# A change to a kernel

A Trainium2 kernel in raw Bass. Each change is traced through the code before it is run; then its result is given, and at the end why.

## The inputs

From the reference program:

~~~python
D_MODEL = 2048
BATCH = 1
SEQ = 256
DEPTH = 1
HEAD_DIM = 64
ATTN_WIDTH = D_MODEL // 2
N_Q_HEADS = ATTN_WIDTH // HEAD_DIM
N_KV_HEADS = N_Q_HEADS // 4
GQA_GROUP = N_Q_HEADS // N_KV_HEADS
N_BRANCH = 3
CMP_LEN = 32
CMP_STRIDE = 16
CMP_OVERLAP = CMP_LEN // CMP_STRIDE
SLC_LEN = 64
SLC_TOPK = 16
WINDOW = 512
Q_BLOCK = 64
CONV_CHANNELS = D_MODEL - ATTN_WIDTH
CONV_TAPS = 31
D_MIX = ATTN_WIDTH + CONV_CHANNELS
D_FF = ((8 * D_MODEL // 3 + 255) // 256) * 256
FFN_CONV_TAPS = 3
N_BUCKETS = 32
MAX_DISTANCE = 128
NORM_EPS = 1e-6
NEG_INF = -1e30
Q_COLS = ATTN_WIDTH
KV_COLS = N_BRANCH * 2 * N_KV_HEADS * HEAD_DIM
GATE_COLS = N_BRANCH * N_Q_HEADS
CONV_IN_COLS = 2 * CONV_CHANNELS
IN_COLS = Q_COLS + KV_COLS + GATE_COLS + CONV_IN_COLS
CHUNK = 64
Q_BLOCK_2 = 128
EPS = 1e-6
NEG_INF_2 = -1e30
MLA_HEADS = 16
MLA_Q_RANK = 768
MLA_KV_RANK = 512
MLA_NOPE = 128
MLA_ROPE = 64
MLA_V = 128
MLA_QK = MLA_NOPE + MLA_ROPE
ROPE_THETA = 10000.0
DIFF_HEADS = 8
def setup_inputs(seed=0):
    out = dict(first_inputs(seed))
    for name, value in second_inputs(seed + 1).items():
        if name != "x":
            out[name + "_2"] = value
    return out
def setup_inputs(seed=0):
    import zlib
    import numpy as np
    out = dict(_drawn_inputs(seed))
    spreads = {}
    factors = {'mix_norm_g': 3.949,
     'conv_b': 4.287,
     'conv_ln_g': 4.081,
     'conv_ln_b': 8.0,
     'ffn_norm_g': 3.248,
     'ffn_conv_b': 6.289,
     'attn_norm_g_2': 3.416,
     'b_gate_2': 21.687,
     'q_norm_g_2': 8.0,
     'kv_norm_g_2': 8.0,
     'lambda_k2_2': 4.734,
     'diff_norm_g_2': 24.047,
     'ffn_norm_g_2': 11.922,
     'final_norm_g_2': 21.855}
    for name, (base, spread) in spreads.items():
        noise = np.random.default_rng([zlib.crc32(name.encode()), seed]).standard_normal(out[name].shape)
        drawn = base * np.exp(spread * noise) if base else spread * noise
        out[name] = __import__('jax').numpy.asarray(drawn.astype(out[name].dtype))
    for name, factor in factors.items():
        out[name] = (out[name] * factor).astype(out[name].dtype)
    return out
~~~

## The kernel

This version passes the check below. Parts that the changes do not touch are left out, as marked.

~~~python
import math
from contextlib import ExitStack
import numpy as np
import concourse.bass as bass
from concourse import mybir
T = 256
D = 2048
P = 128
KT = D // P
QB = T // P
HD = 64
NQ, NKV = 16, 4
GRP = NQ // NKV
NBR = 3
CLEN, CSTR = 32, 16
NCMP = T // CSTR - 1
NCMP0 = (P - CLEN) // CSTR + 1
TAPS = 31
CCH = 1024
CT = CCH // P
KV0 = NQ * HD
GATE0 = KV0 + NBR * 2 * NKV * HD
CONV0 = GATE0 + NBR * NQ
# ... lines 24 to 41 left out
GC = 256
# ... lines 43 to 65 left out
PHASES = [("conv", 32, 1, 16), ("kv", 24, 1, 12), ("gates", 2, 1, 1), ("q", 16, 1, 8), ("w_out_conv", 16, 1, 16),
# ... lines 67 to 89 left out
NSA_SEG = ((784, 784 + NCMP0), (512, 640), (640, 768), (768, 768 + NCMP), (0, 256), (256, 512))
# ... lines 91 to 103 left out
    before = sum(transfers(ph, k) for k in range(j + 1) if slot_of(ph, k)[0] == s)
# ... lines 105 to 107 left out
        self.eng, self.sem, self.at, self.k, self.i, self.per = eng, sem, 0, 0, None, 0
# ... lines 109 to 159 left out
def program(nc, A, cst_d, out):
# ... lines 161 to 165 left out
    with ctx:
# ... lines 167 to 169 left out
        def sem(name):
            if name not in sems:
                sems[name] = ctx.enter_context(nc.semaphore(name))
            return sems[name]
# ... lines 174 to 179 left out
        hp = sb("hp", [P, KT, 2 * T], f32r)
# ... lines 181 to 189 left out
        banks = ctx.enter_context(nc.psum_tensor("banks", [P, 8, 512], f32))
        bias_d = nc.dram_tensor("bias_by_distance", (NQ, 3 * P), f32, kind="Internal").ap()
# ... lines 192 to 212 left out
        qT = area(W0, KT // 2, T)
# ... lines 214 to 216 left out
        biasT = area(z, NQ, T); z += NQ * T
        kvT = area(z, NBR, 2, 2, T); kvflat = area(z, 4 * NBR, T); z += 4 * NBR * T
# ... lines 219 to 224 left out
        gtok = area(z, QB, NBR * NQ); z += QB * NBR * NQ
        pos_rows = area(z, 2, 2, HD); z += T
        w2 = area(z, 2, HD); z += 2 * HD
        hid = area(z, 2, 2, 32); z += 2 * 2 * 32
        g_sb = area(z, T); z += T
        assert z <= 15700, z
        S = [spare(800 * a, 800) for a in range(3)]
# ... lines 232 to 289 left out
        bias_win = yp_f[:, 0:NQ * T].rearrange("p (h n) -> p h n", n=T)
        w1k, w1v = (yp_f[:, (NQ + 8 * kv) * T:(NQ + 8 * kv + 8) * T].rearrange("p (l n) -> p l n", n=HD) for kv in range(2))
# ... lines 292 to 299 left out
        def unit_words(ph, j):
            if ph == "mla" and j < 2:
                return 3 * 384
            return 3 * GC if ph in ("down1_2", "down2_2") else 4 * GC
        FIRST = {n: m for (n, *_), (m, *_) in zip(PHASES, PHASES[1:])}
        @block.sync
        def _(sp):
            sp.dma_start(x_tok, A["x"][0].rearrange("(b p) d -> p b d", p=P)).then_inc(loaded["x"], 16)
            sp.dma_start(cst[:], cst_d).then_inc(loaded["cst"], 16)
            def unit(ph, i, j, parts):
                s, r = slot_of(ph, j)
                sp.wait_ge(lo_ready[s], i * (UPS[ph] // R) + (r + 1))
                for dst, src in parts:
                    sp.dma_start(dst(s), src).then_inc(raw_ready[s], 16)
            def view(k, n, a=0, b=None):
                return lambda s, k0=0, k1=None: w_raw[:, s, 0:k * n].rearrange("p (k n) -> p k n", n=n)[:, k0:k1, a:b]
            def halves(ph, i, j, w, kt0, k, col, n=GC):
                v = view(k, n)
                h = k // 2 if k > 1 else 1
                unit(ph, i, j, [(lambda s: v(s, 0, h), rows(w, kt0, h, ds(col, n))),
                                (lambda s: v(s, h, k), rows(w, kt0 + h, k - h, ds(col, n)))])
            def gemm(ph, w, k0, ktiles, col0):
                ku = ktiles // 4
                with sp.Fori(0, STEPS[ph]) as i:
                    for g in range(2):
                        col = sp.snap(i * (2 * GC) + (col0 + g * GC))
# ... lines 326 to 328 left out
            for t in range(CT):
                for u in range(4):
                    unit("conv", 0, 4 * t + u, [(lambda s, h=h: w_raw[:, s, 0:4 * GC].rearrange(
                        "p (k n) -> p k n", n=GC)[:, :, h * P:(h + 1) * P],
                        rows(w_in, 4 * u, 4, ds(CONV0 + h * CCH + t * P, P))) for h in range(2)])
                if t == 0:
                    for half in range(2):
                        lo, hi_ = half * HD, (half + 1) * HD
                        for kv, w1 in enumerate((w1k, w1v)):
                            sp.dma_start(w1[lo:hi_], A["cmp_w1"][0, kv].rearrange("(l d) j -> d l j", d=HD)).then_inc(loaded["cmp"], 16)
                            sp.dma_start(pos_rows[0:CLEN, kv, half, :], A["cmp_pos"][0, kv]).then_inc(loaded["cmp"], 16)
                            sp.dma_start(w2[lo:hi_, kv, :], A["cmp_w2"][0, kv]).then_inc(loaded["cmp"], 16)
            for g in range(6):
                for u in range(4):
                    halves("kv", 0, 4 * g + u, w_in, 4 * u, 4, KV0 + g * GC)
            for u in range(2):
                halves("gates", 0, u, w_in, 8 * u, 8, GATE0, P)
            for g in range(4):
                for u in range(4):
                    unit("q", 0, 4 * g + u, [(lambda s, par=par, c=c: w_raw[:, s, 0:4 * GC].rearrange(
                        "p (k c a d) -> p k c a d", k=4, c=2, a=2)[:, :, c, par, :],
                        rows(w_in, 4 * u, 4, ds(g // 2 * 2 * GC + par * GC + g % 2 * P + c * HD, HD)))
                        for par in range(2) for c in range(2)])
            w_o = A["w_out"][0]
            for n in range(KT):
                halves("w_out_conv", 0, n, w_o, CT, CT, n * P, P)
            with sp.Fori(0, STEPS["w_out"]) as i:
                for g in range(2):
                    col = sp.snap(i * (2 * GC) + g * GC)
                    for u in range(2):
                        src = w_o[512 * u:512 * u + 512].rearrange("(a g d) n -> a d g n", a=2, g=GRP)
                        unit("w_out", i, 2 * g + u, [(lambda s, a=a: w_raw[a * HD:(a + 1) * HD, s, 0:4 * GC].rearrange(
                            "p (k n) -> p k n", n=GC), src[a][:, :, ds(col, GC)]) for a in range(2)])
            def ffn(blk, wa, ca0, wg, cg0, wd):
                for p, (t0, n) in enumerate(PARTS):
                    ph = f"up{blk}_{p}"
                    with sp.Fori(0, STEPS[ph]) as i:
                        for g, (w, c) in enumerate(((wa, ca0), (wg, cg0))):
                            col = sp.snap(i * GC + (c + t0 * P))
# ... lines 368 to 373 left out
            for u in range(4):
                halves("latent_last", 0, u, w2_in, 4 * u, 4, 4 * GC)
            for u in range(2):
                unit("kpe", 0, u, [(lambda s, h=h: w_raw[:, s, 0:8 * P].rearrange(
                    "p (k n) -> p k n", n=P)[:, :, h * ROPE:(h + 1) * ROPE],
                    rows(w2_in, 8 * u, 8, slice(KPE0, DQ0))) for h in range(2)])
            w_uq = A["w_uq_2"][0]
            with sp.Fori(0, STEPS["mla"]) as i:
                h0 = [sp.snap(i * (2 * MQK) + h * MQK) for h in range(2)]
                r0 = [sp.snap(i * (2 * MQK) + (h * MQK + NOPE)) for h in range(2)]
                ckv = [sp.snap(i * 512 + GC * u) for u in range(2)]
                cg = sp.snap(i * GC + BG0)
                for u in range(2):
# ... lines 387 to 392 left out
                    unit("mla", i, u, parts)
# ... lines 394 to 398 left out
            with sp.Fori(0, STEPS["diff"]) as i:
                cols = [sp.snap(i * GC + c) for c in (DQ0, DK0, DV0, BG0 + D)]
# ... lines 401 to 412 left out
        def _(act):
# ... lines 414 to 416 left out
            act.dma_start(small[0:NBKT, 0:NQ], A["rel_bias"]).then_inc(loaded["bias_rows"], 16)
# ... lines 418 to 468 left out
            def norm(between):
                root(ROOT[0])
                between()
                for b in range(4):
                    act.wait_ge(sem("normed"), b + 1)
                    nc.scalar.activation(hp[:, 4 * b:4 * b + 4, 0:T], nrm[:, 4 * b:4 * b + 4, :], ACT.Copy)\
# ... lines 475 to 481 left out
            def finished(ph, p):
# ... lines 483 to 485 left out
                for t in range(2 * p, 2 * p + 2):
                    if k == 3:
                        nc.scalar.activation(sq_g[:, t, :], x[:, t, :], ACT.Square, scale=vcol("final_norm_g", t)).then_inc(sem("squares_g"), 1)
                    dst = nrm[:, t, :] if k == 5 else (yp if k == 4 else hp)[:, t, 0:T]
# ... lines 490 to 500 left out
            def his(ph, i, j0, j1):
                for j in range(j0, j1):
                    hi(ph, i, j)
            x_squares("x_transposed", 1)
            his("conv", 0, 0, 3)
            norm(lambda: hi("conv", 0, 3))
            def glu_sigmoid(t):
                act.wait_ge(chunk_out, C0["conv"] + 2 * t + 2 + LEAD)
                nc.scalar.activation(banks[:, 6, 0:T], glu[:, t % 2, 1, :], ACT.Sigmoid).then_inc(sem("glu_sigmoid"), 1)
            for t in range(CT):
                ph, j = ("conv", 4 * t + 4) if t + 1 < CT else ("kv", 0)
                his(ph, 0, j, j + 2)
                if t:
                    glu_sigmoid(t - 1)
# ... lines 515 to 524 stand in the diff
            nc.scalar.activation(gtok, gtok, ACT.Sigmoid).then_inc(sem("gates_sigmoid"), 1)
            act.wait_ge(sem("conv_centred"), 1)
            nc.scalar.activation(conv_sq, conv_y, ACT.Square).then_inc(sem("conv_squares"), 1)
            his("q", 0, 8, 12)
            root(ROOT["conv"], nv_conv)
            his("q", 0, 12, 16)
            act.wait_ge(sem("conv_affine"), 1)
            nc.scalar.activation(conv_sq, conv_y, ACT.Sigmoid).then_inc(sem("conv_sigmoid"), 1)
            def exps(h):
                act.wait_ge(sem("nsa_max"), h + 1)
                e, m, l = S[h % 3 if h > 1 else 3 + h], m_nsa[h % 3], l_nsa[h % 3]
                for j, (lo, hi_) in enumerate(NSA_SEG):
                    ins = nc.scalar.activation(e[:, lo:hi_], e[:, lo:hi_], ACT.Exp, bias=m[:, j:j + 1], scale=-1.0,
                                               accum_out=l[:, j:j + 1])
                ins.then_inc(sem("nsa_exp"), 1)
            def turned(h):
                act.wait_ge(sem("nsa_turned"), h + 1)
                late, early = NSA_BANK[h % 3], NSA_BANK[h % 3] + 1
                nc.scalar.activation(ptA[h % 2], banks[:, late, :], ACT.Copy)
                nc.scalar.activation(ptB[h % 2][:, 0:256], banks[:, early, 0:256], ACT.Copy)
                nc.scalar.activation(ptB[h % 2][0:NCMP, 256:512], banks[0:NCMP, early, 256:512], ACT.Copy).then_inc(sem("nsa_pt"), 1)
            def y_hi(n):
                act.wait_ge(sem("nsa_pv"), n + 1)
                nc.scalar.activation(yp[:, n, 0:T], banks[:, 1, 0:T], ACT.Copy).then_inc(sem("nsa_hi"), 1)
            def next_hi(n):
                if n < 12:
                    hi("w_out_conv", 0, n + 4)
                else:
# ... lines 553 to 568 stand in the diff
                if n == 0:
                    next_hi(0)
                next_hi(2 * n + 1)
            y_hi(NQ // 2 - 1)
            closing("w_out")
            tiny_root(ROOT[1], tiny(0), tiny(1))
            def ffn(blk):
                for p, (t0, n) in enumerate(PARTS):
                    up = f"up{blk}_{p}"
                    done = (blk - 1) * FT // 2 + t0 // 2
                    def gate(i):
                        act.wait_ge(sem("ffn_gate"), i + (done + 1))
                        nc.scalar.activation(sg, cg, ACT.Sigmoid).then_inc(sem("ffn_sigmoid"), 1)
# ... lines 582 to 584 left out
                    else:
# ... lines 586 to 593 left out
                        def conv_step(i, last):
# ... lines 595 to 597 left out
                            his(ph, nxt, 0, 4)
# ... lines 599 to 608 left out
                        his(up, 0, 4, 7)
# ... lines 610 to 649 left out
            def mla(i, last):
                ph, nxt = ("mla_proj", 0) if last else ("mla", i + 1)
                his("mla", i, 5, 8)
                soft2("mla", None, i)
                his(ph, nxt, 0, 3)
                gate_sigmoid("mla", i, 0, merged)
                his(ph, nxt, 3, 4 if last else 5)
# ... lines 657 to 663 left out
            def diff(i, last):
                ph, nxt = ("diff_proj", 0) if last else ("diff", i + 1)
                his("diff", i, 7, 13)
                soft2("diff", DSCALE, i)
                his("diff", i, 13, 16)
                his(ph, nxt, 0, 2)
                act.wait_ge(sem("o_out"), i + 1)
                nc.scalar.activation(o_sq, o_sb, ACT.Square).then_inc(sem("o_squares"), 1)
                his(ph, nxt, 2, 4)
                root(i + ROOT["heads"])
                if not last:
                    his(ph, nxt, 4, 5)
# ... lines 676 to 678 left out
                if not last:
                    his(ph, nxt, 5, 7)
            his("diff", 0, 4, 7)
# ... lines 682 to 696 left out
        def _(pool):
# ... lines 698 to 700 left out
            pool.dma_start(bias_d, bias_row[0:NQ, :]).then_inc(sem("bias_stored"), 16)
            pool.wait_ge(sem("bias_stored"), 16)
            pool.dma_start(bias_win, bass.AP(bias_d.tensor, 0, [[1, P], [3 * P, NQ], [1, T]])).then_inc(loaded["bias"], 16)
            for ph in ("conv", "kv", "gates", "q"):
# ... lines 705 to 718 left out
        def _(dve):
# ... lines 720 to 728 left out
            def lows(ph, i, j0, j1):
                for j in range(j0, j1):
                    lo(ph, i, j)
            def first(ph):
                lows(ph, 0, 0, min(4, UPS[ph]))
            def used(ph, i, j):
                dve.wait_ge(unit_used, i * UPS[ph] + (U0[ph] + j + LEAD))
            def take(dst, b, rows=P):
                v.tensor_reduce(dst, pair(b)[0:rows], X, ALU.add).then_inc(chunk_out, 1)
# ... lines 738 to 745 left out
            def stream(ph, out_a, out_b, work=None, pre_next=True, low=0):
                def step(i, last, j0=4):
                    lows(ph, i, j0, UPS[ph])
                    used(ph, i, UPS[ph] // 2)
                    out_a(i)
                    if not last:
                        lows(ph, i + 1, 0, 4)
                    elif pre_next:
                        first(FIRST[ph])
                    used(ph, i, UPS[ph])
# ... lines 756 to 761 left out
            def finished(ph, t):
                k = CLOSING[ph]
                h = (yp if k == 4 else hp)[:, t, :]
# ... lines 765 to 767 left out
            def closing(ph):
                split = CLOSING[ph] != 5
                for i in range(STEPS[ph]):
                    nxt = (ph, i + 1) if i + 1 < STEPS[ph] else (FIRST.get(ph), 0)
                    lows(ph, i, 4, UPS[ph])
# ... lines 773 to 775 left out
                    used(ph, i, UPS[ph] // 2)
                    residual(0)(i)
                    if nxt[0]:
                        lows(*nxt, 0, 3)
# ... lines 780 to 782 left out
                    used(ph, i, UPS[ph])
                    residual(2)(i)
                    if nxt[0]:
                        lows(*nxt, 3, 4)
# ... lines 787 to 799 left out
            def spread(k, ph):
# ... lines 801 to 813 left out
                lows(ph, 0, 4, 6)
# ... lines 815 to 830 left out
            def norm():
# ... lines 832 to 837 left out
                def low(b):
                    dve.wait_ge(sem("normed_hi"), b + 1)
                    v.tensor_tensor(hp[:, 4 * b:4 * b + 4, T:], nrm[:, 4 * b:4 * b + 4, :],
                                    hp[:, 4 * b:4 * b + 4, 0:T].bitcast(f32), ALU.subtract).then_inc(sem("normed_lo"), 1)
# ... lines 842 to 849 left out
            v.memset(bias_row[0:NQ, T:], NEG)
            v.tensor_copy(bias_row[0:NQ, 0:T], banks[0:NQ, 7, 0:T]).then_inc(sem("bias_row"), 1)
# ... lines 852 to 862 left out
            lows("conv", 0, 0, 3)
# ... lines 864 to 866 left out
            def to(dst, c0):
                def run(i):
                    for c in range(2):
                        take(tile(dst, i * 4 + (c0 + c)), c0 + c)
# ... lines 871 to 873 left out
            def taps(n0, n1):
                for n in range(n0, n1):
                    pr, k = divmod(n, TAPS)
                    for a in range(2):
                        t = 2 * pr + a
                        acc, src, w = banks[:, 7, a * T:(a + 1) * T], u[:, t, k + 2:k + 2 + T], vcol("conv_w", t + k * CT)
                        if k == 0:
                            ins = v.tensor_scalar(acc, src, w, vcol("conv_b", t), ALU.mult, ALU.add)
                        else:
                            ins = v.scalar_tensor_tensor(conv_y[:, t, :] if k == TAPS - 1 else acc, src, w, acc, ALU.mult, ALU.add)
                    link(ins)
            def flipped(k):
                dve.wait_ge(sem("bias_flipped"), k + 1)
                v.tensor_scalar(biasT[:, 2 * k:2 * k + 2, :], banks[:, 4 + k % 2, :].rearrange("p (a n) -> p a n", a=2),
                                HD ** 0.5, None, ALU.mult)\
                    .then_inc(sem("bias_ready"), 1)
            def blocks(kv):
                src = kvT[:, 0, kv].rearrange("p a (n r) -> p (a n) r", r=CSTR)
                for o in range(2):
                    ins = v.tensor_tensor(Xc[:, o], src, posT[:, kv, o * CSTR:(o + 1) * CSTR].unsqueeze(1)
                                          .to_broadcast([P, 2 * CSTR, CSTR]), ALU.add)
                ins.then_inc(sem("blocks"), 1)
            def v_tokens(br):
                dve.wait_ge(sem("v_turned"), br + 1)
                v.tensor_copy(vtm[:, br], banks[:, 4, :].rearrange("p (k a n) -> p k a n", k=QB, a=2)).then_inc(sem("v_tok"), 1)
            for t in range(CT):
                if t >= 2:
                    taps(10 * t - 20, 10 * t - 15)
                used("conv", 0, 4 * t + 4)
                take(glu[:, t % 2, 0, :], t % 2 * 2)
                take(glu[:, t % 2, 1, :], t % 2 * 2 + 1)
                if t >= 2:
                    taps(10 * t - 15, 10 * t - 10)
                flipped(t)
                dve.wait_ge(sem("glu_sigmoid"), t + 1)
                link(v.tensor_tensor(u[:, t, 32:], glu[:, t % 2, 0, :], banks[:, 6, 0:T], ALU.mult))
            for g in range(6):
                taps(60 + 10 * g, 65 + 10 * g)
                if g == 3:
                    dve.wait_ge(sem("hidden_mm"), 1)
                    blocks(1)
                used("kv", 0, 4 * g + 4)
                for c in range(2):
                    take(kvflat[:, 2 * g + c, :], g % 2 * 2 + c)
                if g == 1:
# ... lines 919 to 933 stand in the diff
            for a in range(2):
# ... lines 935 to 943 stand in the diff
                e, m = S[h % 3 if h > 1 else 3 + h], m_nsa[h % 3]
                late, early = banks[:, NSA_BANK[h % 3], :], banks[:, NSA_BANK[h % 3] + 1, :]
                bt = biasT[:, h // 2 // GRP * 2 * GRP + h % 2 * GRP + h // 2 % GRP, :]
                b1, c0 = bt[:, P:T], P + CLEN - 1
                dve.wait_ge(sem("nsa_scores"), h + 1)
                for j, src, b in ((4, late[:, 0:T], bt), (5, late[:, T:], bt), (1, early[:, 0:P], b1), (2, early[:, P:T], b1),
                                  (3, early[:, 256:256 + NCMP], bt[:, CLEN - 1::CSTR]),
                                  (0, early[:, 272:272 + NCMP0], bt[:, c0:c0 + CSTR * (NCMP0 - 1) + 1:CSTR])):
                    lo_, hi_ = NSA_SEG[j]
                    ins = v.tensor_tensor_reduce(e[:, lo_:hi_], src, b, -HD ** -0.5, 3e38, ALU.add, ALU.min, m[:, j:j + 1])
                ins.then_inc(sem("nsa_max"), 1)
            def weighted(h):
                e, l, c = S[h % 3 if h > 1 else 3 + h], l_nsa[h % 3], c_nsa[h % 3]
                head = h // 2 // GRP * 2 * GRP + h % 2 * GRP + h // 2 % GRP
                dve.wait_ge(sem("nsa_exp"), h + 1)
                link(v.reciprocal(l, l))
                three = lambda ap: ap.rearrange("p (b r) -> p b r", r=NBR)
                link(v.tensor_tensor(three(c), three(l), gtok[:, :, NBR * head:NBR * head + NBR], ALU.mult))
                for j, (lo_, hi_) in enumerate(NSA_SEG):
                    ins = v.tensor_scalar(e[:, lo_:hi_], e[:, lo_:hi_], c[:, j:j + 1], None, ALU.mult)
                ins.then_inc(sem("nsa_p"), 1)
            for g in range(4):
                if g == 2:
                    scores(0)
# ... lines 968 to 974 stand in the diff
                    v.tensor_copy(gtok, banks[:, 6, 64:64 + QB * NBR * NQ].rearrange("p (b n) -> p b n", b=QB)).then_inc(sem("gates_tok"), 1)
                    dve.wait_ge(sem("conv_sum"), 1)
                    link(v.tensor_scalar(nv_conv[:, 0, :], banks[:, 7, 0:T], 1.0 / CCH, None, ALU.mult))
                    v.tensor_tensor(conv_y, conv_y, bcast(nv_conv[:, 0, :], CT), ALU.subtract).then_inc(sem("conv_centred"), 1)
                    at.wait_for(sem("conv_centred"), 1)
                if g == 1:
                    dve.wait_ge(sem("gates_sigmoid"), 1)
                    g0 = gtok[:, 0, :].rearrange("p (h r) -> p h r", r=NBR)[:, :, 0]
                    link(v.tensor_scalar(g0, g0, c_("sees"), None, ALU.mult))
                    dve.wait_ge(sem("conv_sum"), 2)
                    v.tensor_scalar(nv_conv[:, 0, :], banks[:, 7, T:], 1.0 / CCH, EPS, ALU.mult, ALU.add).then_inc(sem("variance"), 1)
                    refine(ROOT["conv"], nv_conv)
                    link(v.tensor_tensor(conv_y, conv_y, bcast(nv_conv[:, 2, :], CT), ALU.mult))
                    for t in range(CT):
                        ins = v.tensor_scalar(conv_y[:, t, :], conv_y[:, t, :], vcol("conv_ln_g", t), vcol("conv_ln_b", t),
                                              ALU.mult, ALU.add)
                    ins.then_inc(sem("conv_affine"), 1)
                if g == 2:
# ... lines 993 to 1000 stand in the diff
            def y_lo(n):
                dve.wait_ge(sem("nsa_hi"), n + 1)
                v.tensor_tensor(yp[:, n, T:], banks[:, 1, 0:T], yp[:, n, 0:T].bitcast(f32), ALU.subtract)\
                    .then_inc(sem("nsa_lo"), 1)
            def conv_out(n):
                used("w_out_conv", 0, n + 1)
                v.tensor_tensor(x[:, n, :], banks[:, 0, n % 2 * T:(n % 2 + 1) * T], x[:, n, :], ALU.add).then_inc(chunk_out, 1)
            def next_lo(n):
                if n < 12:
# ... lines 1010 to 1022 stand in the diff
                    y_lo(n - 1)
                next_lo(2 * n)
                if n < NQ // 2 - 1:
                    weighted(2 * n + 2)
                conv_out(2 * n + 1)
                next_lo(2 * n + 1)
                if n < NQ // 2 - 1:
                    weighted(2 * n + 3)
            y_lo(NQ // 2 - 1)
            def residual(c0):
                def run(i):
                    for c in range(c0, c0 + 2):
                        xt = tile(x, i * 4 + c)
# ... lines 1036 to 1040 left out
            def ffn(blk):
# ... lines 1042 to 1044 left out
                for p, (t0, n) in enumerate(PARTS):
                    up, down = f"up{blk}_{p}", f"down{blk}_{p}"
                    done = (blk - 1) * FT // 2 + t0 // 2
                    def conv_in(i, b0, buf):
                        for c in range(2):
                            take(buf[:, c, FTAPS - 1:], b0 + c)
# ... lines 1051 to 1062 left out
                    def conv_step(i, last):
                        ph, nxt = (down, 0) if last else (up, i + 1)
                        used(up, i, 4)
                        conv_in(i, 0, ua)
                        lows(up, i, 7, 8)
                        link(conv(i, 0, ua, ca, 0))
                        lows(ph, nxt, 0, 3)
                        used(up, i, 8)
                        conv_in(i, 2, ug)
                        lows(ph, nxt, 3, 4)
                        conv(i, 1, ug, cg, FT).then_inc(sem("ffn_gate"), 1)
                        if not last:
                            lows(up, nxt, 4, 5)
# ... lines 1076 to 1078 left out
                        if not last:
                            lows(up, nxt, 5, 7)
# ... lines 1081 to 1083 left out
                    def out_a(i):
                        for c in range(2):
                            take(ca[:, c, :], c)
                        link(scaled(ca, i * 4 + (C0[up] + 2 + LEAD)))
                    def out_b(i):
                        take(cg[:, 0, :], 2)
                        take(cg[:, 1, :], 3)
                        scaled(cg, i * 4 + (C0[up] + 4 + LEAD)).then_inc(sem("ffn_gate"), 1)
                    def work(i):
# ... lines 1093 to 1095 left out
                        mid = hp[:, ds(i * 2, 2), :]
# ... lines 1097 to 1099 left out
                    if blk == 1:
                        lows(up, 0, 6 if p == 0 else 4, 7)
# ... lines 1102 to 1120 left out
            for p in range(5):
                used(*lat_units[4 * p][:2], lat_units[4 * p + 3][2] + 1)
                for c in range(2):
                    take(lat[:, 2 * p + c, :], 2 * (p % 2) + c)
# ... lines 1125 to 1135 left out
            used("kpe", 0, 2)
            take(kraw, 3)
# ... lines 1138 to 1169 left out
            def mla(i, last):
                ph, nxt = ("mla_proj", 0) if last else ("mla", i + 1)
                used("mla", i, 2)
                take(qn[:, 0, :], 0)
                take(qn[:, 1, :], 1)
                take(qraw, 2)
                at.wait_for(chunk_out, i * CPS["mla"] + (C0["mla"] + 3 + LEAD))
                link(v.tensor_tensor(qr, qraw, c_("cos"), ALU.mult))
                used("mla", i, 3)
                take(kn[:, 0, :], 3)
                take(vf[:, 0, :], 7)
                lows("mla", i, 5, 6)
                used("mla", i, 4)
                take(kn[:, 1, :], 0)
                take(vf[:, 1, :], 1)
# ... lines 1185 to 1189 left out
                lows("mla", i, 6, 8)
# ... lines 1191 to 1211 left out
                lows(ph, nxt, 0, 2)
                used("mla", i, 8)
                take(gt[:, 0, :], 3)
                take(gt[:, 1, :], 7)
# ... lines 1216 to 1219 left out
                lows(ph, nxt, 2, 4 if last else 5)
# ... lines 1221 to 1225 left out
            def project(ph, c0):
                def run(i):
                    for c in range(c0, c0 + 2):
                        take(tmp[:, c, :], c)
# ... lines 1230 to 1240 left out
            def diff(i, last):
                ph, nxt = ("diff_proj", 0) if last else ("diff", i + 1)
                used("diff", i, 4)
                take(dq[:, 0, :], 0)
                take(dq[:, 1, :], 1)
                scaled(dq, i * 8 + (C0["diff"] + 2 + LEAD))
                lows("diff", i, 7, 11)
                used("diff", i, 8)
                take(dk[:, 0, :], 2)
                take(dk[:, 1, :], 3)
                scaled(dk, i * 8 + (C0["diff"] + 4 + LEAD)).then_inc(sem("diff_qk"), 1)
                lows("diff", i, 11, 13)
# ... lines 1253 to 1268 left out
                lows("diff", i, 13, 14)
                used("diff", i, 12)
                take(vf[:, 0, :], 0)
                take(vf[:, 1, :], 1)
                scaled(vf, i * 8 + (C0["diff"] + 6 + LEAD)).then_inc(sem("diff_v"), 1)
                lows("diff", i, 14, 16)
# ... lines 1275 to 1277 left out
                lows(ph, nxt, 0, 2)
                dve.wait_ge(sem("diff_pv"), i + 1)
                v.tensor_copy(o_sb, banks[:, 7, :].rearrange("p (a n) -> p a n", a=2)).then_inc(sem("o_out"), 1)
                lows(ph, nxt, 2, 3)
                used("diff", i, 16)
                take(gt[:, 0, :], 2)
                take(gt[:, 1, :], 3)
# ... lines 1285 to 1287 left out
                lows(ph, nxt, 3, 4)
# ... lines 1289 to 1292 left out
                if not last:
                    lows(ph, nxt, 4, 5)
# ... lines 1295 to 1297 left out
                if not last:
                    lows(ph, nxt, 5, 7)
            lows("diff", 0, 4, 7)
            loop("diff", diff)
            def split_merged(i):
                m, h = merged[:, ds(i * 4, 4), :], hp[:, ds(i * 4, 4), :]
# ... lines 1304 to 1317 left out
        def _(pe):
            mm = nc.tensor.matmul
            def turn(dst, src, rows=P):
                return nc.tensor.transpose(dst, src, ident[0:rows, 0:rows])
            def folded(ph, j, k0, ku, o, rhs, kt_last):
                s, r = slot_of(ph, j)
                pe.wait_ge(lo_ready[s], r + 2)
                for k in range(ku):
                    kt, wh, wl = k0 + k, w_hi[:, s, k * P:(k + 1) * P], w_lo[:, s, k * P:(k + 1) * P]
                    mm(o, wh, rhs[:, kt, 0:T], start=k == 0, stop=False)
                    mm(o, wh, rhs[:, kt, T:], start=False, stop=False)
                    ins = mm(o, wl, rhs[:, kt, 0:T], start=False, stop=kt == kt_last)
                ins.then_inc(unit_used, 1)
            def unit(ph, i, j, k0, ku, cols, where, rhs, kt_last, operand=None, kt_first=0):
                s, r = slot_of(ph, j)
                if operand:
                    pe.wait_ge(*operand)
                pe.wait_ge(lo_ready[s], i * (UPS[ph] // R) + (r + 2))
                for k in range(ku):
                    kt = k0 + k
                    for c, b in enumerate(where):
                        at = k * cols + c * P
                        mm(banks[:, b, :], w_hi[:, s, at:at + P], rhs[:, kt, :], start=kt == kt_first, stop=False)
                        ins = mm(banks[:, b, 0:T], w_lo[:, s, at:at + P], rhs[:, kt, 0:T], start=False, stop=kt == kt_last)
                ins.then_inc(unit_used, 1)
            def free(ph, i, chunks):
                pe.wait_ge(chunk_out, i * CPS[ph] + (C0[ph] + chunks + LEAD))
            def gemm(ph, rhs, ktiles, operand, between={}):
# ... lines 1346 to 1348 left out
                def step(i, hooks={}):
                    for g in range(2):
                        free(ph, i, -2 + 2 * g)
                        for u in range(nu):
                            if (g, u) in hooks:
                                hooks[g, u]()
                            unit(ph, i, nu * g + u, u * ku, ku, GC, (2 * g, 2 * g + 1), rhs, ktiles - 1, operand(u))
# ... lines 1356 to 1373 left out
            def stats(k, tiles):
                if 0 in tiles:
                    mm(banks[:, STAT, 0:4], ident, zeros, start=True, stop=False, skip_group_check=True)
                for src, done, name, at in ((sq, "summed", "squares", 0), (sq_g, "summed_g", "squares_g", 2)):
                    if name == "squares_g" and k != 3:
                        continue
                    for t in tiles:
# ... lines 1381 to 1384 left out
                        for b in range(QB):
                            ins = mm(banks[:, STAT, at + b:at + b + 1], src[:, t, b * P:(b + 1) * P], ones[:, 0:1],
# ... lines 1387 to 1389 left out
            def spread(k):
                pe.wait_ge(sem("diagonal"), NTH[k] + 1)
                if k == 3:
                    mm(banks[:, 5, T:], ones, nv[:, 1, :], start=True, stop=True)
                mm(banks[:, 5, 0:T], ones, nv[:, 0, :], start=True, stop=True).then_inc(sem("spread"), 1)
            def opening(k, at):
                return {(0, 1): lambda: stats(k, (0, 1, KT - 2, KT - 1)), at: lambda: spread(k)}
            def sums(dst, src, n):
                for t in range(n):
                    ins = mm(dst, ones, src[:, t, :], start=t == 0, stop=t == n - 1)
                return ins
            def norm():
                for t in range(KT):
                    if t % 2 == 0:
                        pe.wait_ge(sem("squares"), t // 2 + 1)
                    ins = mm(banks[:, 4, 0:T], ones, sq[:, t, :], start=t == 0, stop=t == KT - 1)
# ... lines 1406 to 1408 left out
            mm(banks[0:NQ, 7, 0:T], small[0:NBKT, 0:NQ], c_("onehot", NBKT, 0, T), start=True, stop=True).then_inc(sem("bias_mm"), 1)
# ... lines 1410 to 1430 left out
            for t in range(CT):
                free("conv", 0, 2 * t - 2)
                for u in range(4):
                    unit("conv", 0, 4 * t + u, 4 * u, 4, GC, (t % 2 * 2, t % 2 * 2 + 1), hp, KT - 1, normed(0)(u) if t == 0 else None)
# ... lines 1435 to 1438 left out
                mm(banks[:, 4 + t % 2, :], c_("flip"), bias_win[:, 2 * t:2 * t + 2, :], start=True, stop=True).then_inc(sem("bias_flipped"), 1)
            def hidden(kv, w1):
                pe.wait_ge(sem("blocks"), kv + 1)
                for l in range(CLEN):
                    o, r = divmod(l, CSTR)
                    for a in range(2):
                        h = slice(a * HD, (a + 1) * HD)
                        blk = Xc[h, o].rearrange("p (a n) r -> p a n r", a=2)[:, :, o:o + NCMP, r]
                        ins = mm(banks[h, 6, 32 * kv:32 * kv + 2 * NCMP].rearrange("p (a n) -> p a n", a=2), w1[h, l, :], blk,
                                 start=l == 0, stop=l == CLEN - 1, skip_group_check=True)
                ins.then_inc(sem("hidden_mm"), 1)
            def v_turn(br):
                for k in range(QB):
                    for a in range(2):
                        ins = turn(banks[:, 4, (2 * k + a) * P:(2 * k + a + 1) * P], kvT[:, br, 1, a, k * P:(k + 1) * P])
                ins.then_inc(sem("v_turned"), 1)
            for g in range(6):
                free("kv", 0, 2 * g - 2)
                for u in range(4):
                    unit("kv", 0, 4 * g + u, 4 * u, 4, GC, (g % 2 * 2, g % 2 * 2 + 1), hp, KT - 1)
                if g == 1:
                    pe.wait_ge(loaded["cmp"], 16 * 12)
                    pe.wait_ge(sem("bias_ready"), 8)
                    for kv in range(2):
                        ins = turn(banks[:, 5, kv * CLEN:(kv + 1) * CLEN], pos_rows[0:CLEN, kv].rearrange("p a d -> p (a d)"), CLEN)
# ... lines 1464 to 1486 stand in the diff
                    pe.wait_ge(sem("nsa_pt"), 2 * n - 1)
                heads = [(slice(a * HD, (a + 1) * HD), NSA_BANK[(2 * n + a) % 3]) for a in range(2)]
                for br in range(2):
                    for r, b in heads:
                        mm(banks[:, b, br * T:(br + 1) * T], qT[r, n, P:T], kvT[r, 1 + br, 0, pr, :], start=True, stop=True)
                    for r, b in heads:
                        mm(banks[:, b + 1, br * P:(br + 1) * P], qT[r, n, 0:P], kvT[r, 1 + br, 0, pr, 0:P], start=True, stop=True)
                kc = kcm[:, pr * NCMP:(pr + 1) * NCMP]
                for r, b in heads:
                    mm(banks[:, b + 1, 256:256 + NCMP], qT[r, n, P:T], kc[r], start=True, stop=True)
# ... lines 1497 to 1507 stand in the diff
                    ins.then_inc(sem("gates_turned"), 1)
                    pe.wait_ge(sem("conv_done"), 1)
                    sums(banks[:, 7, 0:T], conv_y, CT).then_inc(sem("conv_sum"), 1)
                if g == 1:
                    pe.wait_ge(sem("conv_squares"), 1)
                    sums(banks[:, 7, T:], conv_sq, CT).then_inc(sem("conv_sum"), 1)
                if g == 2:
                    pe.wait_ge(sem("v_tok"), 2)
                    pe.wait_ge(sem("cmp_kv"), 1)
                    pe.wait_ge(sem("gates_tok"), 1)
                    pe.wait_ge(sem("variance"), ROOT["conv"])
                    scores(0)
            def turns(h):
# ... lines 1521 to 1527 left out
                turn(banks[0:NCMP, s + 1, 384:512], e[:, 768:768 + NCMP]).then_inc(sem("nsa_turned"), 1)
            def values(n):
                pr = n // GRP
# ... lines 1531 to 1533 left out
                for j in range(6):
                    for a in range(2):
                        r = slice(a * HD, (a + 1) * HD)
                        o, pa, pb = banks[r, 1, 0:T], ptA[a], ptB[a]
                        dst, vt, pt = ((o, vtm[:, 0, 0, pr, r], pa[:, 0:T]), (o, vtm[:, 1, 0, pr, r], pa[:, T:2 * T]),
                                       (o[:, P:T], vtm[:, 0, 1, pr, r], pb[:, 0:P]), (o[:, P:T], vtm[:, 1, 1, pr, r], pb[:, P:T]),
                                       (o[:, 0:P], vcm[0:NCMP0, pr, r], pb[0:NCMP0, 256:384]),
                                       (o[:, P:T], vcm[0:NCMP, pr, r], pb[0:NCMP, 384:512]))[j]
                        ins = mm(dst, vt, pt, start=j == 0, stop=j == 5, skip_group_check=True)
                ins.then_inc(sem("nsa_pv"), 1)
            def conv_unit(n):
                free("w_out_conv", 0, n)
                folded("w_out_conv", n, CT, 8, banks[:, 0, n % 2 * T:(n % 2 + 1) * T], yp, KT - 1)
            for n in range(NQ // 2):
                turns(2 * n)
                if n == 0:
                    free("q", 0, 8)
                else:
                    conv_unit(2 * n)
                if n < NQ // 2 - 1:
# ... lines 1554 to 1560 left out
            pe.wait_ge(sem("nsa_lo"), NQ // 2)
            gemm("w_out", yp, CT, lambda u: None)
            def ffn(blk, k):
                h, m = (hp, yp) if blk == 1 else (yp, hp)
# ... lines 1565 to 1569 left out
            gemm("latent", hp, KT, normed(3), opening(3, (1, 0)))
            free("latent_last", 0, -2)
            for u in range(4):
                unit("latent_last", 0, u, 4 * u, 4, GC, (0, 1), hp, KT - 1)
            mm(banks[:, 6, T:T + 2], ones, small[:, 8:10], start=True, stop=True).then_inc(sem("lambda_mm"), 1)
            free("latent_last", 0, 0)
            for u in range(2):
                unit("kpe", 0, u, 8 * u, 8, P, (3,), hp, KT - 1)
            def latent_sums():
                mm(banks[:, 4, 0:4], ident, zeros, start=True, stop=False, skip_group_check=True)
                for t in range(QT + KVT):
                    pe.wait_ge(sem("latent_squares"), t // 2 + 1)
                    at = 0 if t < QT else 2
                    for b in range(QB):
                        ins = mm(banks[:, 4, at + b:at + b + 1], latsq[:, t, b * P:(b + 1) * P], ones[:, 0:1],
# ... lines 1585 to 1587 left out
            def mla_q(i):
                for u in range(2):
                    unit("mla", i, u, 3 * u, 3, 384, (0, 1, 2), latp, QT - 1, (sem("latent_lo"), QT // 2))
            def mla_pv(i):
                for a in range(2):
                    pe.wait_ge(sem("mla_pt"), 2 * i + (a + 1))
                    o = banks[:, 5, a * T:(a + 1) * T]
                    mm(o, vt2[:, 2 * a, :], pt2[:, a, 0:T], start=True, stop=False)
                    ins = mm(o[:, P:T], vt2[:, 2 * a + 1, :], pt2[:, a, T:3 * P], start=False, stop=True)
                ins.then_inc(sem("mla_pv"), 1)
            def mla(i, last):
                ph = "mla"
                free(ph, i, 0)
                unit(ph, i, 2, 0, 4, GC, (3, 7), lat_kv, KVT - 1, (sem("latent_lo"), (QT + KVT) // 2))
                free(ph, i, 2)
                unit(ph, i, 3, 0, 4, GC, (0, 1), lat_kv, KVT - 1)
                free(ph, i, 3)
                mm(banks[:, 6, 0:T], c_("rot"), qraw, start=True, stop=True).then_inc(sem("mla_rot"), 1)
                free(ph, i, 5)
                unit(ph, i, 4, 0, 4, GC, (3, 7), hp, KT - 1)
                pe.wait_ge(sem("mla_q"), i + 1)
                free(ph, i, 7)
                for b in range(QB):
                    qs, ks = slice(b * P, (b + 1) * P), slice(0, (b + 1) * P)
                    for a in range(2):
                        mm(banks[:, 4 + a, b * P:b * P + (b + 1) * P], qn[:, a, qs], kn[:, a, ks], start=True, stop=False)
                    for a in range(2):
                        h = slice(a * ROPE, (a + 1) * ROPE)
                        ins = mm(banks[:, 4 + a, b * P:b * P + (b + 1) * P], qr[h, qs], kpe[h, ks], start=False, stop=True)
# ... lines 1617 to 1621 left out
                for u in range(1, 4):
                    unit(ph, i, 4 + u, 4 * u, 4, GC, (3, 7), hp, KT - 1)
# ... lines 1624 to 1633 left out
            free("mla", 0, -1)
            mla_q(0)
            pe.wait_ge(sem("kpe_scaled"), 1)
            mm(banks[:, 6, 0:T], c_("rot"), kraw, start=True, stop=True).then_inc(sem("kpe_turned"), 1)
            pe.wait_ge(sem("latent_diagonal"), 1)
            mm(banks[:, 5, 0:T], ones, nv[:, 0, :], start=True, stop=True).then_inc(sem("latent_row"), 1)
# ... lines 1640 to 1643 left out
            def diff_q(i):
                free("diff", i, -2)
                for u in range(4):
                    unit("diff", i, u, 4 * u, 4, GC, (0, 1), hp, KT - 1)
            def diff(i, last):
                ph = "diff"
                def piece(j, u0, u1, where):
                    for u in range(u0, u1):
                        unit(ph, i, 4 * j + u, 4 * u, 4, GC, where, hp, KT - 1)
                free(ph, i, 0)
                piece(1, 0, 4, (2, 3))
                free(ph, i, 2)
                piece(2, 0, 1, (0, 1))
                pe.wait_ge(sem("diff_qk"), i + 1)
                for a in range(2):
                    for b in range(QB):
                        ins = mm(banks[:, 4 + a, b * P:b * P + (b + 1) * P], dq[:, a, b * P:(b + 1) * P], dk[:, a, 0:(b + 1) * P],
# ... lines 1661 to 1674 left out
                for c in range(2):
                    o = banks[:, 7, c * T:(c + 1) * T]
                    mm(o, vt2[:, c, :], pt2[:, 0, 0:T], start=True, stop=False)
                    ins = mm(o[:, P:T], vt2[:, 2 + c, :], pt2[:, 0, T:3 * P], start=False, stop=True)
# ... lines 1679 to 1689 left out
            gemm("w_out_2", hp, KT, lambda u: (sem("merged_lo"), u + 1))
# ... lines 1691 to 1720 left out
~~~

## The check

Each version is built for the chip and then run in the instruction-level simulator with its race detector on. The run must end, and the outputs must be finite and agree with the reference within bounds. A version can fail by a data race, a semaphore race, a deadlock, NaN or inf, wrong values, a read of memory that it has not written, or a refusal by the build. The simulator fills memory that was never written with NaN and refuses most reads of bytes that still belong to an earlier tile.

## Change 1, to the kernel above

~~~diff
--- before.py
+++ after.py
@@ -515,10 +515,9 @@
                 his(ph, 0, j + 2, j + 4)
             his("kv", 0, 4, 6)
             glu_sigmoid(CT - 1)
-            his("kv", 0, 6, 22)
+            his("kv", 0, 6, 24)
             act.wait_ge(sem("hidden"), 1)
             nc.scalar.activation(hid[:, 1, :, 0:2 * NCMP], hid[:, 0, :, 0:2 * NCMP], ACT.Sigmoid).then_inc(sem("hidden_sigmoid"), 1)
-            his("kv", 0, 22, 24)
             his("gates", 0, 0, 2)
             his("q", 0, 0, 8)
             act.wait_ge(sem("gates_tok"), 1)
@@ -553,16 +552,18 @@
                     hi("w_out", 0, n - 12)
             exps(0)
             exps(1)
-            his("w_out_conv", 0, 0, 1)
+            turned(0)
             act.wait_ge(sem("conv_gated"), 1)
             nc.scalar.activation(yp[:, CT:KT, 0:T], conv_y, ACT.Copy).then_inc(sem("conv_hi"), 1)
-            his("w_out_conv", 0, 1, 4)
+            his("w_out_conv", 0, 0, 2)
             for n in range(NQ // 2):
-                turned(2 * n)
                 if n:
+                    turned(2 * n)
                     next_hi(2 * n)
                     y_hi(n - 1)
                 turned(2 * n + 1)
+                if n == 0:
+                    his("w_out_conv", 0, 2, 4)
                 if n < NQ // 2 - 1:
                     exps(2 * n + 2)
                     exps(2 * n + 3)
@@ -919,15 +920,18 @@
                     dve.wait_ge(sem("pos_turned"), 1)
                     link(v.tensor_copy(posT, banks[:, 5, 0:2 * CLEN].rearrange("p (a n) -> p a n", a=2)))
                     blocks(0)
-                if g == 3:
+                if g == 4:
                     hv, he = hid[:, 0, :, 0:2 * NCMP], hid[:, 1, :, 0:2 * NCMP]
                     dve.wait_ge(sem("hidden_mm"), 2)
                     v.tensor_copy(hv, banks[:, 6, 0:64].rearrange("p (a n) -> p a n", a=2)[:, :, 0:2 * NCMP]).then_inc(sem("hidden"), 1)
-                if g == 4:
+                if g == 5:
                     dve.wait_ge(sem("hidden_sigmoid"), 1)
                     v.tensor_tensor(hv, hv, he, ALU.mult).then_inc(sem("hidden_act"), 1)
                 if g < 5:
                     taps(65 + 10 * g, 70 + 10 * g)
+            taps(115, 120)
+            used("gates", 0, 2)
+            take(g_sb[0:NBR * NQ, :], 0, NBR * NQ)
             v_tokens(0)
             dve.wait_ge(sem("cmp_mm"), 1)
             v.tensor_copy(kcm[:, 0:2 * NCMP], banks[:, 5, 128:128 + 2 * NCMP])
@@ -935,9 +939,6 @@
                 ins = v.tensor_copy(vcm[0:NCMP, :, a * HD:(a + 1) * HD],
                                     banks[0:NCMP, 5 + a, 256:256 + 2 * HD].rearrange("p (a n) -> p a n", a=2))
             ins.then_inc(sem("cmp_kv"), 1)
-            taps(115, 120)
-            used("gates", 0, 2)
-            take(g_sb[0:NBR * NQ, :], 4, NBR * NQ)
             taps(120, 124)
             v.memset(small[:, 6:7], 0.0).then_inc(sem("conv_done"), 1)
             def scores(h):
@@ -968,7 +969,7 @@
                     scores(1)
                 used("q", 0, 4 * g + 4)
                 for c in range(2):
-                    take(qT[:, 2 * g + c, :], g % 2 * 2 + c)
+                    take(qT[:, 2 * g + c, :], (g + 1) % 2 * 2 + c)
                 if g == 0:
                     v_tokens(1)
                     dve.wait_ge(sem("gates_turned"), 1)
@@ -993,8 +994,8 @@
                     dve.wait_ge(sem("conv_sigmoid"), 1)
                     v.tensor_tensor(conv_y, conv_y, conv_sq, ALU.mult).then_inc(sem("conv_gated"), 1)
                     weighted(0)
+                if g == 3:
                     weighted(1)
-                if g == 3:
                     lows("w_out_conv", 0, 0, 1)
                     dve.wait_ge(sem("conv_hi"), 1)
                     v.tensor_tensor(yp[:, CT:KT, T:], conv_y, yp[:, CT:KT, 0:T].bitcast(f32), ALU.subtract).then_inc(sem("mixed"), 1)
@@ -1010,13 +1011,15 @@
                     lo("w_out_conv", 0, n + 4)
                 else:
                     lo("w_out", 0, n - 12)
-            lows("w_out_conv", 0, 1, 4)
+            lows("w_out_conv", 0, 1, 2)
             for n in range(NQ // 2):
                 if n:
                     conv_out(2 * n)
                 if n < NQ // 2 - 1:
                     scores(2 * n + 2)
                     scores(2 * n + 3)
+                if n == 0:
+                    lows("w_out_conv", 0, 2, 4)
                 if n == 0:
                     conv_out(0)
                 else:
@@ -1464,23 +1467,22 @@
                     ins.then_inc(sem("pos_turned"), 1)
                 if g == 2:
                     hidden(0, w1k)
-                if g == 3:
+                if g == 4:
                     hidden(1, w1v)
-                if g == 4:
-                    pe.wait_ge(sem("hidden_act"), 1)
-                    for a in range(2):
-                        h = slice(a * HD, (a + 1) * HD)
-                        mm(banks[h, 5, 128:128 + 2 * NCMP], w2[h, 0, :], hid[h, 0, 0, 0:2 * NCMP], start=True, stop=True)
-                        for pr in range(2):
-                            c = 256 + pr * HD
-                            ins = mm(banks[0:NCMP, 5 + a, c:c + HD], hid[h, 0, 1, pr * NCMP:(pr + 1) * NCMP], w2[h, 1, :],
-                                     start=True, stop=True)
-                    ins.then_inc(sem("cmp_mm"), 1)
-                    free("kv", 0, 8)
-                    v_turn(1)
-            pe.wait_ge(sem("v_tok"), 1)
+            free("gates", 0, -2)
             for u in range(2):
-                unit("gates", 0, u, 8 * u, 8, P, (4,), hp, KT - 1)
+                unit("gates", 0, u, 8 * u, 8, P, (0,), hp, KT - 1)
+            pe.wait_ge(sem("hidden_act"), 1)
+            for a in range(2):
+                h = slice(a * HD, (a + 1) * HD)
+                mm(banks[h, 5, 128:128 + 2 * NCMP], w2[h, 0, :], hid[h, 0, 0, 0:2 * NCMP], start=True, stop=True)
+                for pr in range(2):
+                    c = 256 + pr * HD
+                    ins = mm(banks[0:NCMP, 5 + a, c:c + HD], hid[h, 0, 1, pr * NCMP:(pr + 1) * NCMP], w2[h, 1, :],
+                             start=True, stop=True)
+            ins.then_inc(sem("cmp_mm"), 1)
+            free("kv", 0, 8)
+            v_turn(1)
             def scores(n):
                 pr = n // GRP
                 if n:
@@ -1497,11 +1499,12 @@
                 for r, b in heads:
                     mm(banks[:, b + 1, 272:272 + NCMP0], qT[r, n, 0:P], kc[r, 0:NCMP0], start=True, stop=True).then_inc(sem("nsa_scores"), 1)
             for g in range(4):
-                free("q", 0, 2 * g - (2 if g >= 2 else 3))
+                free("q", 0, 2 * g - 2 if g else -1)
                 for u in range(4):
-                    unit("q", 0, 4 * g + u, 4 * u, 4, GC, (g % 2 * 2, g % 2 * 2 + 1), hp, KT - 1)
+                    unit("q", 0, 4 * g + u, 4 * u, 4, GC, ((g + 1) % 2 * 2, (g + 1) % 2 * 2 + 1), hp, KT - 1)
                 if g == 0:
                     free("gates", 0, 1)
+                    pe.wait_ge(sem("v_tok"), 1)
                     v_turn(2)
                     for b in range(QB):
                         ins = turn(banks[:, 6, 64 + b * NBR * NQ:64 + (b + 1) * NBR * NQ], g_sb[0:NBR * NQ, b * P:(b + 1) * P], NBR * NQ)
~~~

### Trace

1. The hunks in order.
 - ACT: `his("kv",0,6,24)` now all precede the hidden sigmoid.
 - ACT: `turned(0)` moves before the `conv_gated` wait. `w_out_conv` his are regrouped as 0..2, then 2..4 after `turned(1)`.
 - DVE kv loop: the `hidden` copy moves to g==4 and the `hidden_act` product to g==5. `taps(115,120)` and the gates take (now bank 0) move ahead of `v_tokens(0)` and the kcm/vcm copies.
 - DVE q take: banks `(g+1)%2*2+c`.
 - DVE: `weighted(1)` moves to g==3.
 - DVE: `w_out_conv` lows become 1..2, then 2..4 after `scores(3)`.
 - PE: `hidden(1,w1v)` moves to g==4. Gates go to bank 0 behind `free("gates",0,-2)`, with cmp matmuls and `v_turn(1)` after them.
 - PE: q banks swap, with `free("q",0,-1)` at g=0, and a `v_tok` wait before `v_turn(2)`.

2. Can gates or q overwrite an untaken bank? PHASES gives 16 conv chunks, 12 kv, 1 gates and 8 q. Leaving LEAD aside, C0 of gates is 28 and C0 of q is 29.
 - Gates wait for 26, so kv g=4 (banks 0,1) is taken.
 - q g=0 waits for 28, so kv g=5 (banks 2,3) is taken, and it writes 2,3.
 - q g=1 waits for 29, so gates have left bank 0, and it writes 0,1.
 - q g=2 waits for 31 and reuses 2,3; g=3 waits for 33 and reuses 0,1.
 - DVE takes the same banks: 2,3 / 0,1 / 2,3 / 0,1.
 - After q, `free("q",0,8)` precedes the later printed use of banks 0 and 1.
 This closes.

3. Does the moved hidden chain deadlock? DVE g=3 runs `blocks(1)` after `hidden_mm` 1, which PE gives after its g=2. PE g=4 runs units 16..19, then `hidden(1)` on `blocks` 2. DVE g=4 waits `hidden_mm` 2 and signals `hidden`. ACT has split units up to 23 by then; pool handles the kv lows, and PE g=5 waits only for 8 kv chunks, taken at DVE g=3. The ACT sigmoid follows, then his for gates. DVE g=5 waits `hidden_sigmoid` and gives `hidden_act`, which PE awaits after gates. No cycle appears.

4. Are cmp and `v_turn(1)` inputs ready? cmp writes bank 5 (128..157, 256..383) and bank 6 (256..383). Bank 6 columns 0..63 were copied before `hidden_act`. posT was read from bank 5 before `blocks(0)`. `v_turn(1)` reads kvflat 6,7, written at g=3, and `free("kv",0,8)` covers them. Bank 4's flipped readers ended before `bias_ready` 8. This closes.

5. Which waits left with the old gates position? Formerly DVE ran `v_tokens(0)`, kcm, vcm, `cmp_kv`, taps, and only then the gates take. So `free("gates",0,1)` on PE also meant that the vcm copies were finished. Now the gates take comes first, and chunk 29 says nothing of those copies.

6. Does the new `pe.wait_ge(sem("v_tok"), 1)` restore that? `v_tokens(0)` increments `v_tok` on its own copy from bank 4. After it DVE executes the `cmp_mm` wait, the kcm copy from bank 5, vcm a=0 from `banks[0:NCMP, 5, 256:384]`, and vcm a=1 from `banks[0:NCMP, 6, 256:384]`. Only this last one increments `cmp_kv`. Thus `v_tok`=1 precedes the bank 6 read.

7. What does PE do after `v_tok`? `v_turn(2)` writes bank 4, ordered by `v_tok`. Next, `turn(banks[:, 6, 64 + b * NBR * NQ:...])` writes bank 6 columns 64..159 on all 128 partitions. The vcm copy reads bank 6 partitions 0..14, columns 256..383. The columns are disjoint, but the bank and the first quadrant are the same. The Trainium skill's PSUM page says a TensorE write and a VectorE read of one bank and quadrant at once raise a collision even on disjoint columns, and that guarding must be by bank and quadrant.

8. Could another edge order them? PE at q g=0 passes `free("q",0,-1)` (chunk 28, before the copies), four unit waits on `lo_ready` (pool's lows for q), chunk 29, and `v_tok` 1. ACT's q his 0..8 follow the hidden sigmoid and wait for nothing after the vcm copy in the printed lines. `cmp_kv` is awaited by PE only at g==2, after these turns. The v_turn and turn lines stand contiguous in the printed hunk, so no left-out wait falls between them. Four q units usually delay PE past the small copies, so the two may not overlap in time; nevertheless no printed semaphore orders them.

9. Does the ACT regrouping deadlock? `turned(0)` needs `turns(0)`, fed by `weighted(0)` at DVE g==2 after `exps(0)`. DVE's first `w_out_conv` low needs hi 0, which now follows `turned(0)` and `conv_hi`; neither needs that low. `turned(1)` needs `weighted(1)`, issued before the low. PE `scores(1)` needs `nsa_pt` 1, from `turned(0)`. DVE lows 2..4 need hi 2 and 3, after `turned(1)`. The inner PE lines of that loop are left out, but the printed edges form no cycle.

10. Could the early `turned(0)` overwrite conv data? `conv_gated`'s product precedes `weighted(0)` on DVE, and `turned(0)` follows `nsa_turned` 1. Lines 1521 to 1527, which hold the wait on `nsa_p`, are left out; the order of the pair stands if they hold it.

11. Bank rotation, the hidden chain and the regrouped splits hold. The fault is the unordered bank 6 pair: DVE's vcm read against PE's gate transposes, since the gates take no longer follows `cmp_kv`. Data would probably be right by timing, so a checker blind to bank conflicts would let it through; a race detector tracking banks should report it first.

Verdict before the run: it fails with a data race (chance of passing: 23 in 100).

### Result

The version failed with a data race.

~~~text
PsumBankConflict: PSUM bank conflict (core 0): PE WRITE(banks) and the earlier DVE READ(banks) both use PSUM bank 6, partitions 0-31, and nothing orders them: the earlier instruction is DVE instruction #343 and engine PE is only synchronized with DVE instructions through #340.
Prior Instruction I-5954 : DVE TensorCopy out=[dt.float32@arena_set+14016:[[15700, 15], [128, 2], [1, 64]]] in=[dt.float32@banks_set+3328:[[4096, 15], [1, 128]]]  update:S[cmp_kv]++1
Current Instruction I-10878 :  PE Matmult out=[dt.float32@banks_set+3136:[[4096, 128], [1, 48]]] in=[dt.float32@cst_set:[[2185, 48], [1, 48]], dt.float32@arena_set+14912:[[15700, 48], [1, 128]]] start_tensor_calc=True stop_tensor_calc=True is_transpose=True tile_size=(64, 128) tile_position=(0, 0) 
~~~

## Trying a fix

Steps 5 to 8 found this. DVE #343, bank offset 3328 = 6*512+256, is the last `vcm` copy, incrementing `cmp_kv`. PE's write at 3136 = 6*512+64 is the gate turn. The `v_tok` wait reaches only #340, so PE needs `cmp_kv` before those turns.

~~~diff
--- before.py
+++ after.py
@@ -1507,4 +1507,5 @@
                     pe.wait_ge(sem("v_tok"), 1)
                     v_turn(2)
+                    pe.wait_ge(sem("cmp_kv"), 1)
                     for b in range(QB):
                         ins = turn(banks[:, 6, 64 + b * NBR * NQ:64 + (b + 1) * NBR * NQ], g_sb[0:NBR * NQ, b * P:(b + 1) * P], NBR * NQ)
~~~

`cmp_kv` is incremented by #343 itself, so both gate turns follow the bank 6 read, while `v_turn(2)` keeps its `v_tok` guard. DVE reaches that copy after `cmp_mm` and `v_turned` 1, both issued by PE before q, so the wait adds no cycle. No space or count changes. The remaining risk is a second fault hidden in the regrouped head loop, whose inner PE lines are partly left out. Chance of passing: 79 in 100.

The patched version passed the check.

The pass confirms that waiting for `cmp_kv` orders the reported pair and that nothing hidden behind it fails; the patched version was not run on a chip. This cures the fault and keeps every hunk of the change. The gate turns can no longer overlap the `vcm` copies. The later `cmp_kv` wait at g==2 is now redundant. No hunk was tested alone.

## Why change 1 failed

PSUM is guarded by bank and quadrant, disjoint columns included: the message and the Trainium skill's PSUM page both say so. Before the change, the gates `take` stood after the `cmp_kv` copies on DVE, so `free("gates", 0, 1)` on PE covered them. The page has an overlap of this kind raise `PSUM_COLLISION` and return wrong reads, so a chip run is exposed whenever the two coincide in time.

The trace in hindsight. The forecast was right. Step 6 decided it, on which copy carries which increment; step 7 named the pair and step 8 found no other edge. The result settles the doubt in step 11 whether the checker tracks banks rather than bytes. Step 8's doubt, whether the two overlap in time, did not matter to a detector that asks for an order. Steps 9 and 10 rested on left-out lines, and the patched version, which keeps those regroupings, met no fault there.

To carry over. When an instruction whose increment another engine waits for is moved earlier, list the accesses that it used to follow and now precedes. For each one that conflicts with a later access on the waiting engine, check that some wait still orders the two. In PSUM, two engines conflict by bank and quadrant rather than by columns.
